# A change to a kernel

A Trainium2 kernel in raw Bass. Each change is traced through the code before it is run; then its result is given, and at the end why.

## The inputs

From the reference program:

~~~python
D_MODEL = 1024
BATCH = 1
SEQ = 128
DEPTH = 2
DEC_BATCH = 1
DEC_SEQ = 512
PAST_LEN = 128
GRID_W = 64
POOL_WINDOWS = (2, 4, 8, 16)
POOL_GROUP = 128
POOL_WIDTH = POOL_GROUP * len(POOL_WINDOWS)
N_HEADS = 8
QK_NOPE = 64
QK_ROPE = 32
QK_HEAD = QK_NOPE + QK_ROPE
V_HEAD = 64
Q_RANK = 384
KV_RANK = 256
ATTN_WIDTH = N_HEADS * V_HEAD
MIX_WIDTH = POOL_WIDTH + ATTN_WIDTH
IN_WIDTH = POOL_WIDTH + Q_RANK + KV_RANK + QK_ROPE
N_EXPERTS = 16
N_GROUPS = 4
EXPERTS_PER_GROUP = N_EXPERTS // N_GROUPS
TOP_K = 2
D_EXPERT = 256
ROPE_BASE = 10000.0
EPS = 1e-6
Q_BLOCK = 128
kernel_name = 'hybrid_pool_mla_moe_diffusion_step'
_drawn_inputs = setup_inputs
def setup_inputs(seed: int = 0) -> dict:
    key = jax.random.key(seed)
    ks = jax.random.split(key, 32)
    def nrm(k, shape, s):
        return jax.random.normal(k, shape, jnp.float32) * s
    def gain(k, shape):
        return 1.0 + 0.05 * jax.random.normal(k, shape, jnp.float32)
    return {
        'x_prompt': nrm(ks[0], (BATCH, SEQ, D_MODEL), 1.0),
        'x_sample': nrm(ks[1], (DEC_BATCH, DEC_SEQ, D_MODEL), 1.0),
        'cache_ckv': nrm(ks[2], (DEC_BATCH, DEPTH, PAST_LEN, KV_RANK), 1.0),
        'cache_krope': nrm(ks[3], (DEC_BATCH, DEPTH, PAST_LEN, QK_ROPE), 1.0),
        'c': nrm(ks[4], (DEC_BATCH, D_MODEL), 1.0),
        'c_ctx': nrm(ks[5], (D_MODEL,), 1.0),
        'ada_w': nrm(ks[6], (DEPTH, D_MODEL, 6 * D_MODEL), 0.5 * D_MODEL ** -0.5),
        'ada_b': nrm(ks[7], (DEPTH, 6 * D_MODEL), 0.02),
        'norm1_g': gain(ks[8], (DEPTH, D_MODEL)),
        'norm2_g': gain(ks[9], (DEPTH, D_MODEL)),
        'w_in': nrm(ks[10], (DEPTH, D_MODEL, IN_WIDTH), D_MODEL ** -0.5),
        'pool_w': nrm(ks[11], (DEPTH, len(POOL_WINDOWS), POOL_GROUP, POOL_GROUP), POOL_GROUP ** -0.5),
        'pool_scale': gain(ks[12], (DEPTH, POOL_WIDTH)),
        'q_a_norm_g': gain(ks[13], (DEPTH, Q_RANK)),
        'w_uq': nrm(ks[14], (DEPTH, Q_RANK, N_HEADS * QK_HEAD), Q_RANK ** -0.5),
        'kv_a_norm_g': gain(ks[15], (DEPTH, KV_RANK)),
        'w_ukv': nrm(ks[16], (DEPTH, KV_RANK, N_HEADS * (QK_NOPE + V_HEAD)), KV_RANK ** -0.5),
        'q_norm_g': gain(ks[17], (DEPTH, QK_HEAD)),
        'k_norm_g': gain(ks[18], (DEPTH, QK_HEAD)),
        'w_out': nrm(ks[19], (DEPTH, MIX_WIDTH, D_MODEL), MIX_WIDTH ** -0.5),
        'router_w': nrm(ks[20], (D_MODEL, N_EXPERTS), D_MODEL ** -0.5),
        'router_b': nrm(ks[21], (N_EXPERTS,), 0.01),
        'w_gate': nrm(ks[22], (DEPTH, N_EXPERTS, D_MODEL, D_EXPERT), D_MODEL ** -0.5),
        'w_up': nrm(ks[23], (DEPTH, N_EXPERTS, D_MODEL, D_EXPERT), D_MODEL ** -0.5),
        'w_down': nrm(ks[24], (DEPTH, N_EXPERTS, D_EXPERT, D_MODEL), D_EXPERT ** -0.5),
    }
def setup_inputs(seed=0):
    import zlib
    import numpy as np
    out = dict(_drawn_inputs(seed))
    spreads = {}
    factors = {'cache_ckv': 2.916,
     'cache_krope': 5.507,
     'q_a_norm_g': 6.488,
     'q_norm_g': 8.0,
     'k_norm_g': 8.0}
    for name, (base, spread) in spreads.items():
        noise = np.random.default_rng([zlib.crc32(name.encode()), seed]).standard_normal(out[name].shape)
        drawn = base * np.exp(spread * noise) if base else spread * noise
        out[name] = jnp.asarray(drawn.astype(out[name].dtype))
    for name, factor in factors.items():
        out[name] = (out[name] * factor).astype(out[name].dtype)
    return out
~~~

## The kernel

This version passes the check below. Parts that the changes do not touch are left out, as marked.

~~~python
from contextlib import ExitStack
import numpy as np
import concourse.bass as bass
from concourse import mybir
F32 = mybir.dt.float32
F16 = mybir.dt.float16
I32 = mybir.dt.int32
U32 = mybir.dt.uint32
ALU = mybir.AluOpType
ACT = mybir.ActivationFunctionType
AX = mybir.AxisListType
P = 128
DEPTH = 2
D = 1024
DC = D // P
SEQ, DEC = 128, 512
NT = (SEQ + DEC) // P
NTOK = NT * P
GRID_W = 64
# ... lines 20 to 23 left out
NOPE, ROPE, VH = 64, 32, 64
QH = NOPE + ROPE
QR, KVR = 384, 256
QC, KC = QR // P, KVR // P
INW = POOLW + QR + KVR + ROPE
NE, EG, GE = 16, 4, 4
# ... lines 30 to 37 left out
HALF = 512
CH = 32
NSTEP = 19
# ... lines 41 to 43 left out
NSTEP_MIN = 2 * NTOK // P
NCHUNK = FIRST_CHUNKS * NSTEP
NQ = 3
NSLOT = NSTEP * P
# ... lines 48 to 51 left out
EARLY = [[0, 1], list(range(NT))]
# ... lines 53 to 78 left out
def constants():
# ... lines 80 to 97 left out
    row = np.repeat(np.arange(rows), GRID_W).astype(np.float32)
# ... lines 99 to 117 left out
    half("row", np.tile(i[None, :] + 1, (P, 1)))
    half("step", np.tile(np.arange(NSTEP)[None], (P, 1)))
# ... lines 120 to 130 left out
def step_kernel(nc, x_prompt, x_sample, cache_ckv, cache_krope, c, c_ctx, ada_w, ada_b, norm1_g, norm2_g, w_in, pool_w,
# ... lines 132 to 134 left out
    with es:
        def sb(name, shape, dt=F32):
            return es.enter_context(nc.sbuf_tensor(name, shape, dt))
        def sem(name):
            return es.enter_context(nc.semaphore(name))
        x = sb("x", [P, NT, D])
        actT = sb("actT", [P, DC, NTOK])
        big = sb("big", [P, 39552])
        cst = sb("cst", [P, sum(n for _, n in const_at.values())])
        part_s = sb("part_s", [P, HALF])
        bias_s = sb("bias_s", [P, HALF])
        condT = sb("condT", [P, DC, 32])
        gcol = sb("gcol", [P, DC, 2])
        scol = sb("scol", [P, DC, 2])
        gn1 = sb("gn1", [P, DC])
        g2col = sb("g2col", [P, DC, 2])
        s2col = sb("s2col", [P, DC, 2])
        gn2 = sb("gn2", [P, DC])
        off2 = sb("off2", [2, 2, NE])
        off = sb("off", [P, 2, NE])
        mask16 = sb("mask16", [P, NT, NE], F16)
        rw = sb("rw", [P, DC, NE])
        rb = sb("rb", [P, NE])
        gq = sb("gq", [P, QH])
        gk = sb("gk", [P, QH])
        pscale = sb("pscale", [P, NG])
        kr = sb("kr", [P, NKT, ROPE])
        krr = sb("krr", [P, NKT, ROPE])
        ss = sb("ss", [P, 2 * NT])
        rs = sb("rs", [P, 2 * NT])
        head_ss = sb("head_ss", [P, 2, 2, H])
        head_rs = sb("head_rs", [P, 2, 2, H])
        kr_ss = sb("kr_ss", [P, NKT])
        low_ss = sb("low_ss", [P, NT, 2])
        low_rs = sb("low_rs", [P, NT, 2])
        nmax = sb("nmax", [P, 2])
        mx = sb("mx", [P, 2])
        esum = sb("esum", [P, NU + H])
        rsum = sb("rsum", [P, 2])
# ... lines 174 to 180 stand in the diff
        def k16(name):
            return k_(name).bitcast(F16)
        ident = k_("ident")
        def view(t, lo, shape):
            n = int(np.prod(shape))
            v = t[:, lo:lo + n]
# ... lines 187 to 191 left out
        def at(lo, *shape):
            return view(big, lo, shape)
# ... lines 194 to 239 left out
        gate = at(37504, 2, D)
        wring = at(0, RING, 6144)
        wg = [at(6144 * s, DC * DE) for s in range(RING)]
        wu = [at(6144 * s + 2048, DC * DE) for s in range(RING)]
        wd = [at(6144 * s + 4096, 2, D) for s in range(RING)]
# ... lines 245 to 251 stand in the diff
            return n * NPIECES + (i + 1 + USED_0)
        def used_in(steps, i):
            return steps * NPIECES + (i + 1 + USED_0 - NPIECES)
# ... lines 255 to 277 left out
        tile_e = view(flat, 1400, (NQ, NSTEP))
        cut0, cut1, both, to_a, to_b0, to_b3 = (flat[:, 1500 + NSTEP * i:1500 + NSTEP * (i + 1)] for i in range(6))
# ... lines 280 to 288 left out
        moved = view(big, rt + 1960, (NT, NE))
        idx = big[:, 35600:35600 + NSTEP].bitcast(U32)
        eland = big[:, 35620:35620 + NQ * NSTEP].bitcast(I32)
# ... lines 292 to 298 stand in the diff
        onep = big[:, rt + 2840:rt + 3480].bitcast(F16).rearrange("p (j n) -> p j n", n=P)
        oneb = big[:, rt + 3480:rt + 3480 + 2 * NT * NSTEP // 2].bitcast(F16).rearrange("p (j n) -> p j n", n=NSTEP)
        part_l = [view(big, rt + 3700 + P * i, (P,)) for i in range(2)]
# ... lines 302 to 304 left out
        rel, gates_e = big[:, 37376:37376 + 2 * NT], big[:, 37386:37386 + 2 * NT]
        slot_e = big[:, 37396:37396 + 2 * NT].bitcast(U32)
        lim = big[:, 37406:37407]
        hot_e = [part_s[:, t * P:(t + 1) * P] if t < 4 else big[:, 37248:37376] for t in range(NT)]
        hot_b = [bias_s[:, t * P:(t + 1) * P] if t < 4 else big[:, 35072:35200] for t in range(NT)]
        hotT = [flat[:, 4096 + t * P:4096 + (t + 1) * P] for t in range(NT)]
        diag_e = {t: flat[:, 4736 + i * P:4736 + (i + 1) * P] for i, t in enumerate(DIAG[-1])}
        def early_rows_of(l, t, w):
            i = 2 * EARLY[l].index(t) + w
# ... lines 314 to 322 left out
        yb = xn[1]
# ... lines 324 to 327 left out
        pair = [es.enter_context(nc.psum_tensor(f"pair{i}", [P, 2 * HALF], F32)) for i in range(2)]
# ... lines 329 to 331 left out
        def by_row(a, lo=0, hi=P):
            return a.rearrange("q (k p) -> q p k", k=DC)[:, lo:hi, :]
# ... lines 334 to 345 left out
        y_rows = nc.dram_tensor("y_rows", [NSLOT, D], F32, kind="Internal").ap()
        mod_rows = nc.dram_tensor("mod_rows", [len(GROUPS), 2, 2 * D], F32, kind="Internal").ap()
# ... lines 348 to 355 left out
        ld_gate, ld_sg = sem("ld_gate"), sem("ld_sg")
# ... lines 357 to 359 left out
        y_fill = sem("y_fill")
        out_done = sem("out_done")
        c_in = [[sem("c_in0_0"), sem("c_in0_1")]] + [[sem(f"c_in{t}")] * 2 for t in range(1, NT)]
        e_idx, e_hot, e_y = sem("e_idx"), sem("e_hot"), sem("e_y")
        e_tc, e_mm = sem("e_tc"), sem("e_mm")
        early_of = lambda l: sum(len(EARLY[i]) for i in range(l))
# ... lines 366 to 371 left out
        x_sq, x_rs, h_ready = lsem("x_sq", 3 * NT), lsem("x_rs", 2 * NT), lsem("h_ready", 2 * NT)
# ... lines 373 to 393 left out
        s_pv, s_oc = lsem("s_pv", 1 + NGRP), lsem("s_oc", 1 + NGRP // 2)
        op_mm, op_g, op_x = (lsem(n, 2 * NT) for n in ("op_mm", "op_g", "op_x"))
        r_mask, r_tot, r_slot, r_fin = (lsem(n, 1) for n in (
# ... lines 397 to 403 stand in the diff
            return next((n for t, n in per_layer.values() if t is s), 0) * l
        ctx_of = lambda t: 0 if t == 0 else 1
        key_tile = lambda t: CTX if t == 0 else t
# ... lines 407 to 410 left out
        def _(sp):
# ... lines 412 to 424 left out
            def load_layer(l, expert_done):
# ... lines 426 to 435 left out
                for dst, src in ((gqa, q_a_norm_g), (gkva, kv_a_norm_g), (gq[:, :], q_norm_g), (gk[:, :], k_norm_g)):
                    sp.dma_start(dst, src[l].rearrange("(a n) -> a n", a=1).broadcast_to([P, dst.shape[1]]))\
                      .then_inc(ld_small, 16)
                sp.dma_start(kr[:, 0, :], cache_krope[0, l]).then_inc(ld_small, 16)
                if l > 0:
                    sp.wait_ge(col2_ev, 2 * l)
                sp.dma_start(gn2[:, :], norm2_g[l].rearrange("(k p) -> p k", p=P), allow_slow_non_contiguous=True)\
# ... lines 443 to 451 stand in the diff
                    for w in range(2):
                        sp.wait_ge(c_in[0][w], l * 16)
                sp.dma_start(vw.wuq[:, :, :], w_uq[l].rearrange("(k p) n -> p k n", p=P)).then_inc(ld_uq, 16)
# ... lines 455 to 473 left out
            rest = y_rows[NSTEP_MIN * P:, :].rearrange("(t p) (a n) -> p t a n", p=P, n=P)
            sp.wait_ge(ld_cond, 16 * 3)
            for t in range(NSTEP - NSTEP_MIN):
                sp.dma_start(rest[:, t], ident.unsqueeze(1).broadcast_to([P, DC, P])).then_inc(y_fill, 16)
            for l in range(DEPTH):
# ... lines 479 to 489 left out
                def spread(dst, gi, lo, count):
                    for c2 in range(2):
                        row = mod_rows[gi, c2, lo:lo + D].rearrange("(a n) -> a n", a=1)
                        sp.dma_start(dst[:, c2, :], row.broadcast_to([P, D])).then_inc(count, 16)
# ... lines 494 to 499 left out
                for n, gi in enumerate(LAYER_GROUPS[l]):
# ... lines 501 to 509 left out
                for h in range(2):
                    sp.dma_start(vw.wo[h][:, :, :], w_out[l, :, h * HALF:(h + 1) * HALF]
                                 .rearrange("(k p) n -> p k n", p=P)).then_inc(ld_wo[h], 16)
                    if h == 0:
                        sp.wait_ge(mod_st, 64 * l + 32)
                        sp.wait_ge(c_x, NT * l)
                        spread(gate, 3 * l + 1, 0, ld_gate)
                rows_out(LAYER_GROUPS[l][-1])
                sp.wait_ge(s_sc, L(s_sc) + NU)
                sp.wait_ge(mod_st, 64 * (l + 1))
# ... lines 520 to 526 stand in the diff
                        steps = sp.value_load(fin[0:1, e - RING:e - RING + 1], min_val=1, max_val=NSTEP)
                        sp.wait_ge(used, used_in(steps, 1))
                    if e > 0:
                        sp.wait_ge(ld_wg, landed(l, e - 1))
                    sp.dma_start(wg[s], w_gate[l, e].rearrange("(p k) n -> p (k n)", k=DC)).then_inc(ld_wg, 16)
                    if e >= RING:
                        sp.wait_ge(used, used_in(steps, 3))
# ... lines 534 to 536 left out
                    if e >= RING:
                        sp.wait_ge(used, used_in(steps, 5))
# ... lines 539 to 541 left out
                def expert_done(e):
                    steps = sp.value_load(fin[0:1, e:e + 1], min_val=1, max_val=NSTEP)
                    sp.wait_ge(used, used_in(steps, 5))
# ... lines 545 to 550 left out
                spread(gate, 3 * l + 2, D, ld_gate)
# ... lines 552 to 565 left out
            for t in range(NT):
                dst = y_prompt[0] if t == 0 else y_sample[0, (t - 1) * P:t * P, :]
                if t < NT - 1:
                    sp.wait_ge(c_x, done + t + 1)
                    sp.dma_start(dst, x[:, t, :]).then_inc(out_done, 16)
                else:
                    sp.wait_ge(e_y, 2 * DEPTH + 1)
                    sp.dma_start(dst[:, 0:HALF], x[:, t, 0:HALF]).then_inc(out_done, 16)
                    sp.wait_ge(c_x, done + t + 1)
                    sp.dma_start(dst[:, HALF:D], x[:, t, HALF:D]).then_inc(out_done, 16)
            sp.wait_ge(out_done, (DEPTH + NT + 1) * 16)
        @block.tensor
        def _(pe):
# ... lines 579 to 584 left out
            def ada_step(gi, k):
# ... lines 586 to 605 left out
                if k == DC - 1:
                    pe.wait_ge(ada_used, gi * DC + DC)
                    pe.sem_inc(ada_mm, 1)
# ... lines 609 to 616 left out
            def early_rows(l):
                pe.wait_ge(e_tc, early_of(l + 1))
                for t in EARLY[l]:
                    if t == 4:
                        pe.wait_ge(c_x, passed(c_x, l) + 1)
                    for n in range(2):
                        dst, cols = early_bank(t)[n], slice(n * HALF, (n + 1) * HALF)
# ... lines 624 to 637 left out
            for l in range(DEPTH):
# ... lines 639 to 669 left out
                def in_part(t, part):
# ... lines 671 to 677 left out
                    if t == 0:
                        pe.wait_ge(ld_win[part], (l + 1) * 16)
                    lo, n, to = ((0, QR, 0), (QR, KVR + ROPE, HALF))[part]
# ... lines 681 to 788 left out
                def scores(un):
# ... lines 790 to 799 left out
                    dst = score_bank(un)
# ... lines 801 to 803 left out
                def turn_prob(un):
# ... lines 805 to 810 left out
                    for k in range(NLK):
                        if k == 3 and un > 0:
                            pe.wait_ge(s_ptb, L(s_ptb) + un)
                        dst = tb4[:, k * P:(k + 1) * P] if k < 3 else tb5[:, (k - 3) * P:(k - 2) * P]
# ... lines 815 to 873 left out
                def turn_x(j):
# ... lines 875 to 884 left out
                    for k in range(4):
                        dst = (tb4, tb5)[k // 2 if j == 2 * NT - 1 else j % 2]
# ... lines 887 to 918 left out
                for j in range(2 * NT):
# ... lines 920 to 924 left out
                    dst = pair[t % 2][:, n * HALF:(n + 1) * HALF]
                    order = [k for k in range(DC) if k != NG - 1] + [NG - 1] if j == 0 else range(DC)
                    for k in order:
# ... lines 928 to 937 left out
                        m = mm(dst, actT[:, k, t * P:(t + 1) * P], vw.wo[n][:, k, :], start=(k == order[0]), stop=(k == order[-1]))
# ... lines 939 to 954 left out
                mm(pos[:, 0:NT, :], k16("upto"), mask16[:, :, :], start=True, stop=False, skip_group_check=True)
                for i in range(NT):
                    after = NT - i
                    m = mm(pos[:, i + 1:i + 1 + after, :], k16("ones16"),
# ... lines 959 to 963 left out
                for t in range(NT):
                    m = mm(pair[1][:, HALF:HALF + 1], onep[:, t, :], k16("token")[:, t:t + 1], start=(t == 0), stop=(t == NT - 1))
# ... lines 966 to 968 left out
                def list_rows():
                    for j in range(2 * NT):
                        if j % NT == 0:
                            pe.wait_ge(r_one, L(r_one) + j // NT + 2)
# ... lines 973 to 979 stand in the diff
                    return m
                def load_place(n):
                    land = pe.value_load(eland[0:1, bass.ds(n, 1)], min_val=16, max_val=landed(DEPTH - 1, NE - 1))
                    place = pe.value_load(eslot[0:1, bass.ds(n, 1)], min_val=0, max_val=RING - 1)
                    return land, bass.ds(place, 1)
                def weights_of(n, i, land, place, first):
                    if i % 2 == 0:
                        pe.wait_ge((ld_wg, ld_wu, ld_wd)[i // 2], land)
                    if not first:
                        for w in w_s:
                            pe.wait_ge(w, n * NPIECES + i)
                    def weights(c, lo, cols):
                        if QUEUE[c] == 0:
                            return wring[:, place, i * PIECE + lo:i * PIECE + lo + cols].rearrange("p a n -> p (a n)")
                        return parts[QUEUE[c]][i % 3][:, lo:lo + cols]
                    return weights
                def products(n, land, place, first):
                    tiles = [(0, P)] if first else TILES
                    pe.wait_ge(b_ta, n + 1)
                    pe.wait_ge(b_td, n + 1)
                    for i in range(4):
                        weights = weights_of(n, i, land, place, first)
                        dst = (tb4, tb5)[i // 2]
                        for k in range(4 * (i % 2), 4 * (i % 2) + 4):
                            for c, (lo, m_) in enumerate(tiles):
                                m = mm(dst[lo:lo + m_, 0:DE], xgT[:, k, lo:lo + m_], weights(c, k % 4 * DE, DE),
                                       start=(k == 0), stop=(k == DC - 1), tile_position=(0, lo), skip_group_check=True)
                        m.then_inc(used, 1)
                def rest(n, land, place, first, last):
                    tiles = [(0, P)] if first else TILES
                    def turn_act(k):
                        pe.wait_ge(b_act, n * 2 + (k + 1))
                        tr((o6, a7)[k][:, 0:P], act_n[:, k * P:(k + 1) * P], ident).then_inc(b_at, 1)
                    if not last:
# ... lines 1014 to 1016 left out
                    if not last:
                        turn_rows(range(3, 5))
                    turn_act(1)
                    if not last:
                        turn_rows(range(5, DC)).then_inc(b_t, 1)
                    pe.wait_ge(b_yd, n + 1)
                    for k in range(2):
                        weights = weights_of(n, 4 + k, land, place, first)
                        pe.wait_ge(b_atc, n * 2 + (k + 1))
                        for j in range(2):
                            for c, (lo, m_) in enumerate(tiles):
                                m = mm(pair[1][lo:lo + m_, j * HALF:(j + 1) * HALF], acT[:, k, lo:lo + m_],
                                       weights(c, j * HALF, HALF), start=(k == 0), stop=(k == 1), tile_position=(0, lo),
                                       skip_group_check=True)
                        m.then_inc(used, 1)
                pe.sem_inc(used, USED_0)
                pe.wait_ge(g_in, 16)
                turn_rows(range(DC)).then_inc(b_t, 1)
                list_rows()
                land_0, place_0 = landed(l, 0), slice(slot_of(0), slot_of(0) + 1)
# ... lines 1037 to 1039 left out
                n_more = pe.value_load(n_more_s[0:1, 0:1], min_val=NSTEP_MIN - 1, max_val=NSTEP - 1)
                rest(0, land_0, place_0, True, False)
                def step(n, last):
                    land, place = load_place(n)
                    products(n, land, place, False)
                    rest(n, land, place, False, last)
# ... lines 1046 to 1048 left out
                pe.wait_ge(e_hot, l + 1)
                for t in EARLY[l]:
                    tr(pair[0][:, t * P:(t + 1) * P], hot_e[t], ident).then_inc(b_t, 1)
            early_rows(DEPTH - 1)
        @block.scalar
        def _(act):
# ... lines 1055 to 1069 left out
            for l in range(DEPTH):
# ... lines 1071 to 1080 left out
                def evac_low(j):
                    if j == 0:
                        act.sem_inc(t_a, 1)
# ... lines 1084 to 1256 left out
                    if j == 6:
                        sig_exp(1, 0, 2)
                evac_x(2 * NT - 1)
# ... lines 1260 to 1266 stand in the diff
                w_a = w_s[0]
                def part_place(n):
                    land = act.value_load(eland[0:1, bass.ds(n + NSTEP, 1)], min_val=16, max_val=landed(DEPTH - 1, NE - 1))
                    place = act.value_load(eslot[0:1, bass.ds(n + NSTEP, 1)], min_val=0, max_val=RING - 1)
                    return land, wring[:, bass.ds(place, 1), :].rearrange("p a n -> p (a n)")
                def part_copy_w(n, part, i):
                    land, slot = part
                    if i % 2 == 0:
# ... lines 1275 to 1289 stand in the diff
                    if last:
# ... lines 1291 to 1304 stand in the diff
                        act.wait_ge(used, used_at(n, 3))
                        for t in DIAG[l]:
                            f(diag_e[t], ident, ACT.Identity, scale=gates_e[:, NT + t:NT + t + 1])
                    act.wait_ge(b_t, n + 1 + len(EARLY[l]))
                    for t in EARLY[l]:
# ... lines 1310 to 1326 stand in the diff
            mhalf = k_("mhalf")
            L = lambda s: passed(s, l)
            chain = [0]
            for l in range(DEPTH):
                vw = lay[l]
                def link(ins):
                    ins.then_inc(pl, 1)
                    chain[0] += 1
                    pool.wait_ge(pl, chain[0])
                def row_rs(j, l=l):
                    pool.wait_ge(x_sq, passed(x_sq, l) + j + 1)
                    link(ts(ss[:, j:j + 1], ss[:, j:j + 1], 1.0, EPS, ALU.mult, ALU.add))
                    tt(rs[:, j:j + 1], ss[:, j:j + 1], mhalf[:, 0:1], ALU.pow).then_inc(x_rs, 1)
                def low_rs_of(t):
                    pool.wait_ge(low_sq, L(low_sq) + t + 1)
                    ts(low_ss[:, t, 0:1], low_ss[:, t, 0:1], 1.0 / QR, EPS, ALU.mult, ALU.add)
                    link(ts(low_ss[:, t, 1:2], low_ss[:, t, 1:2], 1.0 / KVR, EPS, ALU.mult, ALU.add))
                    tt(low_rs[:, t, :], low_ss[:, t, :], mhalf[:, 0:2], ALU.pow).then_inc(low_r, 1)
                def rope_key(j):
# ... lines 1346 to 1361 left out
                    tt(krr[:, kt, 0:hr], krr[:, kt, 0:hr], c2[:, 0:hr], ALU.subtract)
                    tt(krr[:, kt, hr:ROPE], krr[:, kt, hr:ROPE], c2[:, hr:ROPE], ALU.add).then_inc(krr_s, 1)
                def head_rs_of(j, which):
# ... lines 1365 to 1368 left out
                    link(ts(s_, s_, 1.0 / QH, EPS, ALU.mult, ALU.add))
                    tt(head_rs[:, j % 2, which, :], s_, mhalf, ALU.pow).then_inc((q_rs, k_rs)[which], 1)
                def pool_group(g):
# ... lines 1372 to 1375 left out
                    for lv in range(1, g + 1):
                        r, lo = 1 << (lv - 1), 1 << lv
                        hi = PW + 1 - lo
                        a, b = bufs[(lv - 1) % 2], bufs[lv % 2]
                        link(tt(b[:, lo:hi], a[:, lo - r:hi - r], a[:, lo + r:hi + r], ALU.add))
                    w = bufs[g % 2]
                    e = k_("edge")[:, 16 * g:16 * g + 16]
                    for first, n in ((CTX0, SEQ), (LAT0, DEC)):
                        link(tt(w[:, first:first + 8], w[:, first:first + 8], e[:, 0:8], ALU.mult))
                        link(tt(w[:, first + n - 8:first + n], w[:, first + n - 8:first + n], e[:, 8:16], ALU.mult))
                    link(ts(w[:, GAP:PW - GAP], w[:, GAP:PW - GAP], 1.0 / WINDOWS[g], 0.0, ALU.mult, ALU.add))
                    tt(vw.u[:, g, GAP:PW - GAP], w[:, GAP:PW - GAP], vw.u[:, g, GAP:PW - GAP], ALU.subtract)\
# ... lines 1388 to 1391 left out
                for s in range(STEPS + 1):
# ... lines 1393 to 1397 left out
                    if s == NT:
                        pool.wait_ge(in_mm, L(in_mm) + NT)
                        for lo, hi in ((0, GAP), (GAP + SEQ, LAT0), (LAT0 + DEC, PW)):
                            m = nc.gpsimd.memset(vw.u[:, :, lo:hi], 0.0)
# ... lines 1402 to 1422 left out
                def row_rs2(t):
                    j = NT + t
                    pool.wait_ge(x_sq, L(x_sq) + NT + 2 * t + 2)
                    link(ts(ss[:, j:j + 1], ss2[:, 2 * t:2 * t + 1], ss2[:, 2 * t + 1:2 * t + 2], EPS, ALU.add, ALU.add))
# ... lines 1427 to 1430 left out
                b_t = by_layer[l][0]
                def gather(b):
                    if b > 0:
                        pool.wait_ge(b_t, b)
                    nc.gpsimd.indirect_dma_start(
                        xg, None, h2_rows, bass.IndirectOffsetOnAxis(ap=idx[:, b:b + 1], axis=0)).then_inc(g_in, 16)
                pool.wait_ge(h_st[0], L(h_st[0]) + 16 * 3)
                pool.wait_ge(h_st[1], L(h_st[1]) + 16 * 2)
                pool.wait_ge(r_idx, L(r_idx) + 1)
# ... lines 1440 to 1454 stand in the diff
                        bass.IndirectOffsetOnAxis(ap=index[:, w * NT + t:w * NT + t + 1], axis=0)).then_inc(c_in[t][w], 16)
                def reached(s, value):
                    pool.wait_ge(s, value)
                    pool.sem_inc(pl, 1)
# ... lines 1459 to 1465 stand in the diff
                        i = 2 * EARLY[l].index(t) + w
                        if i == 1 and l + 1 == DEPTH:
                            pool.wait_ge(keep_out, 16 * DEPTH)
                        if i == (1 if l == 0 else 2):
                            reached(used, used_in(n_steps, 3))
                        if i == 2 and l == 0:
# ... lines 1472 to 1478 stand in the diff
                            if t == len(EARLY[l]) and w == 0:
                                row_rs(0, l + 1)
        @block.vector
        def _(ve):
# ... lines 1483 to 1488 left out
            def link(ins):
                ins.then_inc(dv, 1)
                chain[0] += 1
                ve.wait_ge(dv, chain[0])
            def add_rows(l, t, w):
                ve.wait_ge(c_in[t][w], (l + 1) * (16 if t == 0 else 32))
                return v.scalar_tensor_tensor(x[:, t, :], lay[l].comb[2 * t + w], gates2[:, w * NT + t:w * NT + t + 1],
# ... lines 1496 to 1503 left out
            def add_last(l, t):
                for n in range(2):
                    cols = slice(n * HALF, (n + 1) * HALF)
# ... lines 1507 to 1522 left out
            def columns_out(gi):
# ... lines 1524 to 1527 left out
                for n in range(2):
                    ks = slice(4 * n, 4 * n + 4)
# ... lines 1530 to 1535 left out
            for l in range(DEPTH):
# ... lines 1537 to 1792 left out
                ve.wait_ge(ld_gate, 64 * l + 32)
# ... lines 1794 to 1800 left out
                tt, ts, red, stt = v.tensor_tensor, v.tensor_scalar, v.tensor_reduce, v.scalar_tensor_tensor
# ... lines 1802 to 1805 left out
                def ranks(out, val, cmp, n):
# ... lines 1807 to 1812 left out
                    link(tt(eq, b, a, ALU.is_equal))
                    link(tt(eq, eq, low_b, ALU.mult))
                    link(red(out, cmp, AX.X, ALU.add))
                def select(n, a, b):
                    qs = slice(a * EG, b * EG)
# ... lines 1818 to 1820 left out
                    link(ts(sg, sg, 1.0, None, ALU.add))
# ... lines 1822 to 1827 left out
                    link(ts(best[:, a:b, :], best[:, a:b, :], 1.0, None, ALU.is_lt))
# ... lines 1829 to 1831 left out
                for j in range(2 * NT):
# ... lines 1833 to 1842 left out
                    v.tensor_tensor(vw.out_s[j % 2], src, gate[:, ctx_of(t), n * HALF:(n + 1) * HALF], ALU.mult)\
# ... lines 1844 to 1868 left out
                ve.wait_ge(dv, chain[0])
                ve.wait_ge(x_rs, L(x_rs) + 2 * NT)
                stt(by_row(xn[0]), by_row(xn[0]), rs[:, 2 * NT - 1:2 * NT], plain(vw.S[:, 1, :]), ALU.mult, ALU.add)\
# ... lines 1872 to 1878 stand in the diff
                tt(onep[:, 0:NT, :], k16("row").unsqueeze(1).broadcast_to([P, NT, P]), bc(slot_0, P), ALU.is_equal)\
                    .then_inc(r_one, 1)
                tot = o6[:, NT * NE:(NT + 1) * NE]
                link(tt(least, bc(tot, NTOK // CH), k16("least").rearrange("p (e k) -> p e k", k=NTOK // CH), ALU.is_gt))
# ... lines 1883 to 1887 left out
                ts(single[:, 1:NE + 1], nb, 1.0, None, ALU.is_equal)
                link(ts(start_m, startx, 0.0, None, ALU.add))
                stt(slot1, by_expert(startx[:, 0:NE]), float(CH), pos, ALU.mult, ALU.add)
                link(ts(start_m, start_m, FIRST_CHUNKS - 1, None, ALU.bitwise_and))
                ts(at_one, start_m[:, 0:NE], 1.0, None, ALU.is_equal)
                ts(at_two, start_m, 2.0, None, ALU.is_equal)
                ts(head, single[:, 0:NE], float(CH), float(CH), ALU.mult, ALU.add)
                link(ts(shift, single[:, 0:NE], float(CH), -2.0 * CH, ALU.mult, ALU.add))
                ts(tail, at_two[:, 1:NE + 1], -4096.0, 4096.0 - 2 * CH, ALU.mult, ALU.add)
# ... lines 1897 to 1908 left out
                link(tt(pick[:, 1, :], den, pick[:, 0, :], ALU.subtract))
                link(ts(slot_i[:, :], pick.rearrange("p w t -> p (w t)"), -1.0, None, ALU.add))
                ts(slot_a[:, :], slot_i[:, :], P - 1, None, ALU.bitwise_and)
                link(ts(slot_b[:, :], slot_i[:, :], 7, None, ALU.logical_shift_right))
                ts(slot_p, slot_a[:, :], 1.0, None, ALU.add)
                link(v.tensor_copy(slot_q, slot_b[:, :]))
                link(tt(oneb, k16("step")[:, 0:NSTEP].unsqueeze(1).broadcast_to([P, 2 * NT, NSTEP]), bc(slot_q, NSTEP), ALU.is_equal))
                for w in range(2):
                    ws = slice(w * NT, (w + 1) * NT)
                    tt(oneb[:, ws, :], oneb[:, ws, :], bc(k16("token")[:, 0:NT], NSTEP), ALU.mult)
                    tt(onep[:, ws, :], k16("row").unsqueeze(1).broadcast_to([P, NT, P]), bc(slot_p[:, ws], P), ALU.is_equal)\
                        .then_inc(r_one, 1)
                ends = startx[:, 1:NE + 1]
                def rows_copy(n):
                    ve.wait_ge(b_t, n)
                    v.tensor_copy(xgT[:, 4:8, :], pair[0][:, HALF:2 * HALF].rearrange("p (k n) -> p k n", n=P)).then_inc(b_td, 1)
                rows_copy(1)
                ve.wait_ge(r_pe1, L(r_pe1) + 2)
                v.tensor_copy(idx[:, 1:NSTEP], pair[1][:, 1:NSTEP]).then_inc(r_idx, 1)
                ts(is_ctx, pair[1][:, 0:NSTEP], float(SEQ), None, ALU.is_lt).then_inc(b_yd, 1)
                link(tt(ecmp, ends.unsqueeze(1).broadcast_to([P, NCHUNK, NE]), bc(k16("chunk"), NE), ALU.is_le))
                link(red(ecnt, ecmp, AX.X, ALU.add))
                ts(fin, ends, float(FIRST_CHUNKS - 1), None, ALU.add)
                link(ts(ecnt, ecnt, float(NE - 1), None, ALU.min))
                e0, e1, e2, e3 = (ecnt.rearrange("p (n j) -> p n j", j=FIRST_CHUNKS)[:, :, j] for j in range(4))
                link(ts(fin, fin, 2, None, ALU.logical_shift_right))
                ts(n_more_s, fin[:, NE - 1:NE], -1.0, None, ALU.add).then_inc(r_fin, 1)
                tt(cut0, e1, e0, ALU.is_gt)
                tt(cut1, e2, e1, ALU.is_gt)
                tt(to_a, e2, e1, ALU.subtract)
                tt(to_b0, e2, e0, ALU.subtract)
                link(tt(to_b3, e1, e3, ALU.subtract))
# ... lines 1941 to 1949 left out
                ts(eland, tile_es, 16.0, float(landed(l, 0)), ALU.mult, ALU.add)
                link(ts(eslot, tile_es, 1.0, 13.0, ALU.add, ALU.mult))
                ve.sem_inc(w_s[1], NPIECES - 1)
                link(ts(eslot, eslot, 6, None, ALU.logical_shift_right))
                link(stt(eslot, eslot, -float(RING), tile_es, ALU.mult, ALU.add))
                ts(eslot, eslot, 1.0, None, ALU.add).then_inc(r_slot, 1)
                ve.wait_ge(r_slot, L(r_slot) + 1)
                ve.wait_ge(r_fin, L(r_fin) + 1)
                w_d = w_s[1]
                def part_place(n):
                    land = ve.value_load(eland[0:1, bass.ds(n + 2 * NSTEP, 1)], min_val=16,
                                         max_val=landed(DEPTH - 1, NE - 1))
                    place = ve.value_load(eslot[0:1, bass.ds(n + 2 * NSTEP, 1)], min_val=0, max_val=RING - 1)
                    return land, wring[:, bass.ds(place, 1), :].rearrange("p a n -> p (a n)")
                def part_copy_w(n, part, i):
                    land, slot = part
                    if i % 2 == 0:
                        ve.wait_ge((ld_wg, ld_wu, ld_wd)[i // 2], land)
                    ve.wait_ge(used, used_at(n, i - 3))
                    v.tensor_copy(parts[2][i % 3], slot[:, i * PIECE:(i + 1) * PIECE]).then_inc(w_d, 1)
# ... lines 1970 to 1973 left out
                for w in range(2):
                    m = tt(hot[:, w], slot1, bc(pick[:, w, :], NE), ALU.is_equal)
                link(m)
                for w in range(2):
                    m = tt(prod[:, w], hot[:, w], gts, ALU.mult)
                link(m)
                for w in range(2):
# ... lines 1981 to 2009 stand in the diff
                        cols = slice(k * P, (k + 1) * P)
# ... lines 2011 to 2026 stand in the diff
                        for h in range(2):
                            cols = slice(h * HALF, (h + 1) * HALF)
# ... lines 2029 to 2039 stand in the diff
                    link(add_early(l, t, 0))
                if t not in DIAG[l]:
                    link(add_early(l, t, 1))
# ... lines 2043 to 2061 left out
~~~

## The check

Each version is built for the chip and then run in the instruction-level simulator with its race detector on. The run must end, and the outputs must be finite and agree with the reference within bounds. A version can fail by a data race, a semaphore race, a deadlock, NaN or inf, wrong values, a read of memory that it has not written, or a refusal by the build. The simulator fills memory that was never written with NaN and refuses most reads of bytes that still belong to an earlier tile.

## Change 1, to the kernel above

~~~diff
--- before.py
+++ after.py
@@ -174,7 +174,7 @@
         mx_c, nmax_c, rsum_c = (sb(n, [P, H]) for n in ("mx_c", "nmax_c", "rsum_c"))
         slot_i = sb("slot_i", [P, 2 * NT], U32)
         gates2 = sb("gates2", [P, 2 * NT])
-        fin_s = sb("fin", [P, NE], I32)
+        fin_s = sb("fin", [P, NE + 1], I32)
         def k_(name):
             a, n = const_at[name]
             return cst[:, a:a + n]
@@ -245,7 +245,7 @@
         parts = [None,
                  [flat[:, 0:PIECE], flat[:, 2 * PIECE:3 * PIECE], flat[:, 3 * PIECE:4 * PIECE]],
                  [flat[:, PIECE:2 * PIECE], at(30720, PIECE), at(30720 + PIECE, PIECE)]]
-        fin = fin_s[:, :]
+        fin, n_more_s = fin_s[:, 0:NE], fin_s[:, NE:NE + 1]
         def slot_of(e):
             return (e + 1) % RING
         def used_at(n, i):
@@ -292,7 +292,6 @@
         eslot = big[:, 35700:35700 + NQ * NSTEP].bitcast(I32)
         is_ctx = big[:, 35780:35780 + NSTEP]
         is_ctx1 = big[:, 35800:35801]
-        n_more_s = big[:, 35802:35803].bitcast(I32)
         slot_0 = big[:, rt + 2710:rt + 2713].bitcast(F16)[:, 0:NT]
         slot_p = big[:, rt + 2690:rt + 2695].bitcast(F16)
         slot_q = big[:, rt + 2700:rt + 2705].bitcast(F16)
@@ -397,7 +396,7 @@
             "r_mask", "r_tot", "r_slot", "r_fin"))
         c_x = lsem("c_x", NT)
         by_layer = [[sem(f"{n}{l}") for n in ("b_t", "b_ta", "b_td", "b_sil", "b_act", "b_at", "b_atc", "b_sel", "b_yd",
-                                              "used", "b_st", "w_a", "w_d")]
+                                              "used", "b_st", "b_end", "w_a", "w_d")]
                     for l in range(DEPTH)]
         moe_in = [sem(f"g_in_{l}") for l in range(DEPTH)]
         def passed(s, l):
@@ -443,9 +442,9 @@
                   .then_inc(ld_gn2, 16)
                 if l > 0:
                     used, b_st = by_layer[l - 1][9:11]
-                    n_steps = sp.value_load(fin[0:1, NE - 1:NE], min_val=NSTEP_MIN, max_val=NSTEP)
+                    n_more = sp.value_load(n_more_s[0:1, 0:1], min_val=NSTEP_MIN - 1, max_val=NSTEP - 1)
                     steps = sp.value_load(fin[0:1, 12:13], min_val=1, max_val=NSTEP)
-                    sp.wait_ge(b_st, n_steps * 16)
+                    sp.wait_ge(b_st, n_more * 16)
                     sp.wait_ge(used, used_in(steps, 5))
                 sp.dma_start(vw.wukv[:, :, :], w_ukv[l].rearrange("(k p) n -> p k n", p=P)).then_inc(ld_ukv, 16)
                 if l > 0:
@@ -520,7 +519,7 @@
                 spread(vw.S, 3 * l + 1, D, ld_sg)
                 spread(vw.G, 3 * l + 2, 0, ld_sg)
                 sp.dma_start(vw.gain, norm2_g[l].rearrange("(a n) -> a n", a=1).broadcast_to([P, D])).then_inc(ld_sg, 16)
-                b_t, b_ta, b_td, b_sil, b_act, b_at, b_atc, b_sel, b_yd, used, b_st, *w_s = by_layer[l]
+                b_t, b_ta, b_td, b_sil, b_act, b_at, b_atc, b_sel, b_yd, used, b_st, b_end, *w_s = by_layer[l]
                 def load_expert(e):
                     s = slot_of(e)
                     if e >= RING:
@@ -973,7 +972,7 @@
                         m = mm(pair[1][:, 0:NSTEP], onep[:, j, :], oneb[:, j, :], start=(j == 0), stop=(j == 2 * NT - 1))
                     m.then_inc(r_pe1, 1)
                 g_in = moe_in[l]
-                b_t, b_ta, b_td, b_sil, b_act, b_at, b_atc, b_sel, b_yd, used, b_st, *w_s = by_layer[l]
+                b_t, b_ta, b_td, b_sil, b_act, b_at, b_atc, b_sel, b_yd, used, b_st, b_end, *w_s = by_layer[l]
                 def turn_rows(ks):
                     for k in ks:
                         m = tr(pair[0][:, k * P:(k + 1) * P], xg[:, k * P:(k + 1) * P], ident)
@@ -1260,7 +1259,7 @@
                 part_copy(NT - 1)
                 sig_exp(3, 3, NT)
                 store_h2(NT - 1)
-                b_t, b_ta, b_td, b_sil, b_act, b_at, b_atc, b_sel, b_yd, used, b_st, *w_s = by_layer[l]
+                b_t, b_ta, b_td, b_sil, b_act, b_at, b_atc, b_sel, b_yd, used, b_st, b_end, *w_s = by_layer[l]
                 def rows_copy(n):
                     act.wait_ge(b_t, n)
                     f(xgT[:, 0:4, :], pair[0][:, 0:HALF].rearrange("p (k n) -> p k n", n=P), ACT.Copy).then_inc(b_ta, 1)
@@ -1275,15 +1274,18 @@
                         act.wait_ge((ld_wg, ld_wu, ld_wd)[i // 2], land)
                     act.wait_ge(used, used_at(n, i - 3))
                     f(parts[1][i % 3], slot[:, i * PIECE:(i + 1) * PIECE], ACT.Copy).then_inc(w_a, 1)
-                def step(n, first, last):
-                    if not first:
-                        part = part_place(n)
+                def step(n, part, following, last):
+                    if part:
                         part_copy_w(n, part, 3)
                     act.wait_ge(used, used_at(n, 1))
                     f(sil, tb4[:, 0:DE], ACT.Silu).then_inc(b_sil, 1)
-                    if not first:
+                    if part:
                         part_copy_w(n, part, 4)
                         part_copy_w(n, part, 5)
+                    if part and following is None:
+                        following = part_place(n + 1)
+                        if n + NSTEP_MIN - 1 < NSTEP - 1:
+                            ahead[n + NSTEP_MIN - 1] = part_place(n + NSTEP_MIN - 1)
                     for k in range(2):
                         act.wait_ge(b_at, n * 2 + (k + 1))
                         f(acT[:, k, :], (o6, a7)[k][:, 0:P], ACT.Copy).then_inc(b_atc, 1)
@@ -1291,14 +1293,13 @@
                         last_rows(n)
                         return
                     rows_copy(n + 2)
-                    if first:
+                    if not part:
                         act.wait_ge(r_fin, L(r_fin) + 1)
                         act.wait_ge(r_slot, L(r_slot) + 1)
-                    part = part_place(n + 1)
+                        following = part_place(n + 1)
                     for i in range(3):
-                        part_copy_w(n + 1, part, i)
-                    act.wait_ge(b_yd, n + 2)
-                    act.dma_start(y_rows[bass.ds(n * P, P), :], yb).then_inc(b_st, 16)
+                        part_copy_w(n + 1, following, i)
+                    return following
                 def last_rows(n):
                     if DIAG[l]:
                         act.wait_ge(e_idx, l + 1)
@@ -1310,17 +1311,21 @@
                         f(hotT[t], pair[0][:, t * P:(t + 1) * P], ACT.Copy).then_inc(e_tc, 1)
                     if l + 1 < DEPTH:
                         act.wait_ge(e_y, 2 * l + 2)
-                        act.dma_start(y_rows[bass.ds(n * P, P), :], yb).then_inc(b_st, 16)
-                act.sem_inc(b_st, 16)
+                        act.dma_start(y_rows[bass.ds(n * P, P), :], yb).then_inc(b_end, 16)
                 act.wait_ge(op_mm, L(op_mm) + 2 * NT)
                 act.sem_inc(w_a, NPIECES - 1)
                 rows_copy(1)
-                act.wait_ge(y_fill, 16 * (NSTEP - NSTEP_MIN))
-                step(0, True, False)
+                ahead = {}
+                part = step(0, None, None, False)
                 n_more = act.value_load(n_more_s[0:1, 0:1], min_val=NSTEP_MIN - 1, max_val=NSTEP - 1)
-                with act.Fori(1, n_more) as i:
-                    step(i, False, False)
-                step(n_more, False, True)
+                for n in range(1, NSTEP_MIN - 1):
+                    part = step(n, part, None, False)
+                last_part = part_place(n_more)
+                ahead[NSTEP_MIN - 1] = part
+                for n in range(NSTEP_MIN - 1, NSTEP - 1):
+                    with act.If(n_more > n):
+                        step(n, ahead[n], ahead.get(n + 1, last_part), False)
+                step(n_more, last_part, last_part, True)
         @block.gpsimd
         def _(pool):
             tt, ts = nc.gpsimd.tensor_tensor, nc.gpsimd.tensor_scalar
@@ -1440,15 +1445,24 @@
                 gather(0)
                 pool.wait_ge(r_idx, L(r_idx) + 2)
                 gather(1)
+                pool.wait_ge(y_fill, 16 * (NSTEP - NSTEP_MIN))
                 pool.wait_ge(r_fin, L(r_fin) + 1)
                 n_steps = pool.value_load(fin[0:1, NE - 1:NE], min_val=NSTEP_MIN, max_val=NSTEP)
-                used, b_st = by_layer[l][9:11]
+                b_yd, used, b_st, b_end = by_layer[l][8:12]
+                def store(n, lo):
+                    pool.wait_ge(b_yd, n + 2)
+                    nc.gpsimd.dma_start(y_rows[lo, :], yb).then_inc(b_st, 16)
                 for b in range(2, NSTEP):
                     if b < NSTEP_MIN:
                         gather(b)
+                        store(b - 2, slice((b - 2) * P, (b - 1) * P))
                     else:
                         with pool.If(n_steps > b):
                             gather(b)
+                            store(b - 2, slice((b - 2) * P, (b - 1) * P))
+                before = pool.value_load(n_more_s[0:1, 0:1], min_val=NSTEP_MIN - 1, max_val=NSTEP - 1)
+                pool.wait_ge(b_yd, before + 1)
+                nc.gpsimd.dma_start(y_rows[bass.ds(before * P - P, P), :], yb).then_inc(b_st, 16)
                 def rows(dst, index, t, w):
                     nc.gpsimd.indirect_dma_start(
                         dst, None, y_rows,
@@ -1459,7 +1473,7 @@
                     chain[0] += 1
                     pool.wait_ge(pl, chain[0])
                 reached(b_t, n_steps)
-                reached(b_st, n_steps * 16)
+                reached(b_st, before * 16)
                 pool.wait_ge(e_idx, l + 1)
                 for t in EARLY[l]:
                     for w in range(2):
@@ -1472,7 +1486,7 @@
                             reached(used, used_in(n_steps, 5))
                         rows(early_rows_of(l, t, w), slot_e, t, w)
                 if l + 1 < DEPTH:
-                    reached(b_st, n_steps * 16 + 16)
+                    reached(b_end, 16)
                     for t in range(len(EARLY[l]), NT):
                         for w in range(2):
                             rows(vw.comb[2 * t + w], slot_i, t, w)
@@ -1872,7 +1886,7 @@
                     .then_inc(h_ready, 1)
                 scale_logits(4).then_inc(r_l, 1)
                 select(3, 3, NT).then_inc(r_mask, 1)
-                b_t, b_ta, b_td, b_sil, b_act, b_at, b_atc, b_sel, b_yd, used, b_st, *w_s = by_layer[l]
+                b_t, b_ta, b_td, b_sil, b_act, b_at, b_atc, b_sel, b_yd, used, b_st, b_end, *w_s = by_layer[l]
                 ve.wait_ge(r_tot, L(r_tot) + 1)
                 pos = o6[:, 0:NT * NE].rearrange("p (t e) -> p t e", e=NE)
                 link(tt(slot_0, pos[:, :, 0], mask16[:, :, 0], ALU.mult))
@@ -1981,29 +1995,25 @@
                     m = red(gates2[:, w * NT:(w + 1) * NT], prod[:, w], AX.X, ALU.add)
                 link(m)
                 ve.sem_inc(r_gate, 1)
-                n_more = ve.value_load(n_more_s[0:1, 0:1], min_val=NSTEP_MIN - 1, max_val=NSTEP - 1)
-                ve.wait_ge(ld_gate, 64 * l + 64)
-                link(tt(gate[:, 0, :], gate[:, 0, :], gate[:, 1, :], ALU.subtract))
-                def early_tables():
+                def early_gates():
                     link(ts(lim, fin[:, NE - 1:NE], float(P), -float(P + 1), ALU.mult, ALU.add))
                     ts(slot_e, slot_i[:, :], lim, None, ALU.min)
                     link(ts(rel, slot_i[:, :], lim, None, ALU.subtract))
                     stt(gates_e, rel, 1.0, gates2[:, :], ALU.is_lt, ALU.mult).then_inc(e_idx, 1)
-                    for w, dst in enumerate((hot_e, hot_b)):
-                        for t in EARLY[l]:
-                            j = w * NT + t
-                            m = ts(dst[t], k16("row"), rel[:, j:j + 1], gates2[:, j:j + 1], ALU.is_equal, ALU.mult)
-                    link(m)
-                    for t in EARLY[l]:
-                        m = tt(hot_e[t], hot_e[t], hot_b[t], ALU.add)
-                    m.then_inc(e_hot, 1)
-                def step(n, first, last):
-                    if last:
-                        early_tables()
-                    if not first:
-                        part = part_place(n)
+                def early_hot(t):
+                    ts(hot_e[t], k16("row"), rel[:, t:t + 1], gates2[:, t:t + 1], ALU.is_equal, ALU.mult)
+                    link(ts(hot_b[t], k16("row"), rel[:, NT + t:NT + t + 1], gates2[:, NT + t:NT + t + 1], ALU.is_equal, ALU.mult))
+                    m = tt(hot_e[t], hot_e[t], hot_b[t], ALU.add)
+                    if t == EARLY[l][-1]:
+                        m.then_inc(e_hot, 1)
+                def step(n, part, following, last):
+                    if part:
                         for i in range(3, NPIECES):
                             part_copy_w(n, part, i)
+                    if following is None:
+                        following = part_place(n + 1)
+                        if part and n + NSTEP_MIN - 1 < NSTEP - 1:
+                            ahead[n + NSTEP_MIN - 1] = part_place(n + NSTEP_MIN - 1)
                     ve.wait_ge(b_sil, n + 1)
                     ve.wait_ge(used, used_at(n, 3))
                     for k in range(2):
@@ -2011,16 +2021,19 @@
                         v.tensor_tensor(act_n[:, cols], sil[:, cols], tb5[:, cols], ALU.mult).then_inc(b_act, 1)
                     if not last:
                         rows_copy(n + 2)
-                        part = part_place(n + 1)
-                        part_copy_w(n + 1, part, 0)
-                    ve.wait_ge(b_st, n * 16 + 16)
+                        part_copy_w(n + 1, following, 0)
+                        if isinstance(n, int) and n == 0:
+                            ve.wait_ge(ld_gate, 64 * l + 64)
+                            link(tt(gate[:, 0, :], gate[:, 0, :], gate[:, 1, :], ALU.subtract))
+                    if part:
+                        ve.wait_ge(b_st, n * 16)
                     v.tensor_copy(is_ctx1, is_ctx[:, bass.ds(n, 1)]).then_inc(b_sel, 1)
                     ve.wait_ge(b_sel, n * 2 + 1)
                     stt(yb, gate[:, 0, :], is_ctx1, gate[:, 1, :], ALU.mult, ALU.add).then_inc(b_sel, 1)
                     if last and l + 1 == DEPTH:
                         link(add_early(l, 0, 0))
                     if not last:
-                        part_copy_w(n + 1, part, 1)
+                        part_copy_w(n + 1, following, 1)
                     ve.wait_ge(used, used_at(n, 5))
                     ve.wait_ge(b_sel, n * 2 + 2)
                     if last:
@@ -2029,11 +2042,23 @@
                             tt(yb[:, cols], pair[1][:, cols], yb[:, cols], ALU.mult).then_inc(e_y, 1)
                         return
                     tt(yb, pair[1][:, :], yb, ALU.mult).then_inc(b_yd, 1)
-                    part_copy_w(n + 1, part, 2)
-                step(0, True, False)
-                with ve.Fori(1, n_more) as i:
-                    step(i, False, False)
-                step(n_more, False, True)
+                    part_copy_w(n + 1, following, 2)
+                    if isinstance(n, int) and n == 2:
+                        early_gates()
+                    if isinstance(n, int) and n - 3 in EARLY[l]:
+                        early_hot(n - 3)
+                    return following
+                ahead = {}
+                part = step(0, None, None, False)
+                n_more = ve.value_load(n_more_s[0:1, 0:1], min_val=NSTEP_MIN - 1, max_val=NSTEP - 1)
+                for n in range(1, NSTEP_MIN - 1):
+                    part = step(n, part, None, False)
+                last_part = part_place(n_more)
+                ahead[NSTEP_MIN - 1] = part
+                for n in range(NSTEP_MIN - 1, NSTEP - 1):
+                    with ve.If(n_more > n):
+                        step(n, ahead[n], ahead.get(n + 1, last_part), False)
+                step(n_more, last_part, last_part, True)
             l = DEPTH - 1
             for t in range(NT):
                 if t > 0:
~~~

### Trace

1. The hunks in order.
   - `fin_s` grows to `NE + 1` columns. `n_more_s` moves from big column 35802 to `fin_s` column 16.
   - `by_layer` gains `b_end` between `b_st` and `w_a`.
   - SP's `load_layer` waits for `b_st` at `n_more * 16`. The unpackings on SP, PE, ACT and DVE gain `b_end`.
   - ACT's `step` takes `part` and `following`. It loses the `b_yd` wait, the y_rows store, the initial `sem_inc(b_st, 16)` and the y_fill wait. `Fori` becomes eight plain steps, nine `If` steps and a last one.
   - Pool takes over the stores of `yb`, waits on y_fill and reads `before`.
   - DVE splits `early_tables` into `early_gates` (step 2) and `early_hot` (steps 3 on), moves the gate subtraction into step 0, and gets the same loop form.

2. Indices of `by_layer`: b_t 0, b_ta 1, b_td 2, b_sil 3, b_act 4, b_at 5, b_atc 6, b_sel 7, b_yd 8, used 9, b_st 10, b_end 11, then w_a and w_d. `by_layer[l][8:12]` gives b_yd, used, b_st, b_end, and `[l - 1][9:11]` gives used, b_st. `*w_s` still holds two, so `w_s[0]` and `w_s[1]` keep their meaning.

3. `n_more_s`. DVE writes it in `ts(n_more_s, fin[:, NE - 1:NE], -1.0, ...).then_inc(r_fin, 1)`, after the linked shift of `fin`. Pool waits for r_fin before `before`; ACT waits for it in step 0 before `n_more`; DVE waits for it before the steps. PE's wait, and any on SP, are in lines left out, but an r_fin wait covers both fields. The growth is 4 bytes per partition; the total cannot be formed because the size of `cst` is left out.

4. Trip counts. NSTEP_MIN is 2*640/128 = 10, so `n_more` is 9 to 18. ACT and DVE run step 0, steps 1 to 8, those of 9 to 17 with `n_more > n`, then `n_more`. For 9 no `If` body runs; for 18 all nine do. Each case gives n_more + 1 steps, as the old `Fori(1, n_more)` did.

5. Does each step have its place? Step 0 returns `part_place(1)`. Steps 1 to 8 load n + 1, and fill `ahead[n + 9]` for 10 to 17, since 8 + 9 = 17 is below 18. `ahead[9]` is step 8's result. The step at 17 takes `last_part`, and runs only when `n_more` is 18. At n_more = 12, step 11 uses `ahead[12]`, equal in content to `last_part`. All loads lie outside the `If` bodies, so no value is undefined on a skipped branch. Places beyond `n_more` are bounded too, because `ecnt` is clamped to NE - 1. About twenty values stay live per engine; the register limit is not printed.

6. Does `link` occur inside an `If`, which would let `chain` run ahead of dv? The step's links need n == 0, n == 2 or n - 3 in EARLY (n at most 7), or the last step, which is unconditional. For n from 9 to 17 none is emitted.

7. Stores on Pool. b = 2 stores step 0 after b_yd reaches 2; is_ctx gives 1 and step 0 gives the second. Plain trips store 0 to 7. With n_steps = 13, b = 10, 11, 12 store 8, 9, 10, and the tail stores before - 1 = 11 at rows 1408 to 1535, waiting for b_yd 13. With n_steps = 10 the tail stores 8. No step is lost or doubled, and `before*P - P` is at least 1024.

8. `yb` reuse. DVE waits `b_st >= n * 16` for n >= 1, which is n complete stores. Store n cannot issue before b_yd n + 2, so one store is in flight at a time. The Trainium skill says that only the full 16 means the data landed, and that two transfers sharing a count can mislead; here they never overlap. The last step's ACT store uses `b_end`, so b_st has a single source of increments.

9. Could Pool block? `gather(b + 1)` now sits behind `store(b - 2)`. Step b - 2 on DVE needs b_t = b for `rows_copy(b)`, given by rest(b - 2) on rows of gather(b - 1), already issued. Step b needs gather(b), also issued before that store. The cycle does not form.

10. DRAM order. y_fill is waited for by Pool before any store past row 1280. ACT's last store follows e_y, which DVE raises after all Pool stores, so the fill is ordered before it. Readers wait for b_st at before*16 and, for the remainder in layer 0, b_end at 16. Layer 1's stores follow b_yd, behind DVE's c_in waits of layer 0.

11. Did the removed `act.wait_ge(b_yd, n + 2)` protect anything else? `sil` of step n + 1 is written after both b_at counts of step n, which follow DVE's reads of `sil`. `acT` follows b_at n + 1, after PE's rest(n). xgT waits for b_t n + 2, after products(n). parts[1] waits for `used_at(n, i - 3)`. PSUM tb4, tb5 and pair[0] are held by b_ta and b_td before PE rewrites them. All are ordered without that wait.

12. Early tables. slot_i, gates2 and fin are linked before the steps. `lim` and `rel` are linked before use, hot_b before the add, and e_idx and e_hot rise once per layer (step 2; step 4 or step 7). Can a loop write spoil them before PE reads them at the end? part_s and bias_s have no visible writer in the steps. The holes 37248 to 37406 and 35072 to 35200 already had to stay clear of everything live at the last step; a buffer dead by then, such as `xg`, could overlap, but its address is left out.

13. e_idx no longer means that DVE reached the last step. Pool's early reads wait for b_t n_steps and b_st before*16 as well, and the later destinations wait for `used`, which follows the copies through PE's `w_s` waits. The destination for i = 1 in layer 1 is left out.

14. The gate subtraction waits for ld_gate 64*l + 64, is linked, and precedes the first `stt(yb, gate...)` in step 0. `early_hot` uses SBUF operands already legal in the old form.

15. No printed line shows a failure. The riskiest new access is Pool's DMA read of `yb` against DVE's rewrite, closed by `ve.wait_ge(b_st, n * 16)` together with `pool.wait_ge(b_yd, n + 2)`. What remains is the unseen address of `xg` against the early tables and the register count. The forecast is a pass.

Verdict before the run: it passes the check (chance of passing: 75 in 100).

### Result

The version passed the check. It also gave the right result on a Trainium2 chip.

## Why change 1 passed

A near version failed with a data race:

~~~text
RaceCondition: Single-core race (core 0)
WRITE(big) without proper synchronization with prior op READ(big) which is SP_sequencer instruction #263, but this WRITE is only synchronized with SP_sequencer instructions through #261.
Prior Instruction I-507 :  SP TensorLoad out=[R[SP_tmp_load_big_506]] in=[dt.int32@big_set+35802:[[39552, 1], [1, 1]]] 
Current Instruction I-7030 : ACT Activation wait:S[x_sq]>=15 out=[dt.float32@big_set+34816:[[39552, 128], [1, 1024]], dt.float32@ss_set:[[10, 128], [1, 1]]] in=[dt.float32@x_set:[[5120, 128], [1, 1024]], 0, 0.03125, 0] func=ActivationFunctionType.Square  update:S[x_sq]++1
~~~

From that version to this one:

~~~diff
--- before.py
+++ after.py
@@ -175,5 +175,5 @@
         slot_i = sb("slot_i", [P, 2 * NT], U32)
         gates2 = sb("gates2", [P, 2 * NT])
-        fin_s = sb("fin", [P, NE], I32)
+        fin_s = sb("fin", [P, NE + 1], I32)
         def k_(name):
             a, n = const_at[name]
@@ -246,5 +246,5 @@
                  [flat[:, 0:PIECE], flat[:, 2 * PIECE:3 * PIECE], flat[:, 3 * PIECE:4 * PIECE]],
                  [flat[:, PIECE:2 * PIECE], at(30720, PIECE), at(30720 + PIECE, PIECE)]]
-        fin = fin_s[:, :]
+        fin, n_more_s = fin_s[:, 0:NE], fin_s[:, NE:NE + 1]
         def slot_of(e):
             return (e + 1) % RING
@@ -293,5 +293,4 @@
         is_ctx = big[:, 35780:35780 + NSTEP]
         is_ctx1 = big[:, 35800:35801]
-        n_more_s = big[:, 35802:35803].bitcast(I32)
         slot_0 = big[:, rt + 2710:rt + 2713].bitcast(F16)[:, 0:NT]
         slot_p = big[:, rt + 2690:rt + 2695].bitcast(F16)
~~~

The risky place is the new reader on SP. `load_layer` now executes `n_more = sp.value_load(n_more_s[0:1, 0:1], ...)`, where the kernel before the change loaded `fin[0:1, NE - 1:NE]` from the separate tensor `fin_s`.

The near version has this SP load while `n_more_s` is still `big[:, 35802:35803].bitcast(I32)`. Its message names the pair: the SP TensorLoad of `big` at 35802, and an ACT Square writing 1024 columns from 34816. That range ends at 35839 and contains 35802, at offset 986. The Square waits for `x_sq` at 15, which is `3 * NT`, so it likely belongs to layer 1. It is synchronized with SP only through #261, and the load is #263.

The three differing hunks put the count in `fin_s[:, NE:NE + 1]`, which that Square does not write. The next writer of that word is DVE's `ts(n_more_s, ...)` in layer 1. DVE has first passed `ve.wait_ge(ld_gate, 64 * l + 32)`, fed by a `spread(gate, 3 * l + 1, 0, ld_gate)` that SP issues later in its own order than the load.

The deciding rule comes from the message: a write over bytes that another engine reads must be synchronized with that read. In the kernel before the change, the printed readers of column 35802 were PE, ACT and DVE, not SP.

The trace in hindsight. The forecast was right. Steps 7, 8 and 9 hold: each `yb` store is issued once, one at a time, and without a cycle.



Step 3 checked the move of `n_more_s` only for who writes the word before its readers. It did not ask who overwrites the old column 35802 afterwards, which is the danger the near version shows, and it did not treat SP as a new reader. Step 15 therefore named the `yb` store as the riskiest access instead.

Steps 3, 12 and 13 rested partly on left-out lines, and step 5 on an unprinted register limit. The pass settles the register count for the build, and the `xg` overlap and the early destinations for the simulated run.

To carry over. When a change gives an engine a new read of a small value kept inside a shared scratch buffer, check every later writer of those columns, the next layer's included, for an ordering with that engine's read.
